# A change to a kernel

A Trainium2 kernel in raw Bass. Each change is traced through the code before it is run; then its result is given, and at the end why.

## The inputs

From the reference program:

~~~python
D_MODEL = 1024
BATCH = 1
SEQ = 1024
DEPTH = 1
DEC_BATCH = 8
DEC_SEQ = 1
PAST_LEN = 4096
PAGE_SIZE = 128
N_META = 16
SSD_HEADS = 8
SSD_HEAD_DIM = 64
SSD_WIDTH = SSD_HEADS * SSD_HEAD_DIM
SSD_GROUPS = 2
D_STATE = 64
CONV_W = 4
CONV_DIM = SSD_WIDTH + 2 * SSD_GROUPS * D_STATE
SSD_CHUNK = 128
MLA_HEADS = 8
QK_NOPE = 64
QK_ROPE = 32
QK_DIM = QK_NOPE + QK_ROPE
V_DIM = 64
MLA_WIDTH = MLA_HEADS * V_DIM
Q_LORA = 384
KV_LORA = 256
ROPE_THETA = 10000.0
Q_BLOCK = 128
ATTN_SCALE = QK_DIM ** -0.5
D_FF = -(-8 * D_MODEL // (3 * 256)) * 256
EPS = 1e-6
IN_COLS = SSD_WIDTH + CONV_DIM + SSD_HEADS + Q_LORA + KV_LORA + QK_ROPE
IN_SPLITS = (SSD_WIDTH, SSD_WIDTH + CONV_DIM, SSD_WIDTH + CONV_DIM + SSD_HEADS,
             SSD_WIDTH + CONV_DIM + SSD_HEADS + Q_LORA, IN_COLS - QK_ROPE)
kernel_name = 'hybrid_ssd_mla_meta_decoder_step'
~~~

The reference program's inputs, by name, type and shape:

~~~text
x_prompt: float32 [1, 1024, 1024]
x_sample: float32 [8, 1, 1024]
cache_kv_latent: float32 [1, 320, 128, 256]
cache_k_rope: float32 [1, 320, 128, 32]
state_conv: float32 [1, 8, 3, 768]
state_ssm: float32 [1, 8, 8, 64, 64]
page_table: int32 [8, 32]
meta_tokens: float32 [16, 1024]
attn_norm_g: float32 [1, 1024]
w_in: float32 [1, 1024, 1960]
conv_w: float32 [1, 4, 768]
conv_b: float32 [1, 768]
dt_bias: float32 [1, 8]
a_log: float32 [1, 8]
d_skip: float32 [1, 8]
ssd_norm_g: float32 [1, 512]
q_norm_g: float32 [1, 384]
w_uq: float32 [1, 384, 768]
kv_norm_g: float32 [1, 256]
w_ukv: float32 [1, 256, 1024]
q_head_g_nope: float32 [1, 64]
q_head_g_rope: float32 [1, 16]
k_head_g_nope: float32 [1, 64]
k_head_g_rope: float32 [1, 16]
mla_out_g: float32 [1, 512]
w_out: float32 [1, 1024, 1024]
ffn_norm_g: float32 [1, 1024]
w_gate: float32 [1, 1024, 2816]
w_up: float32 [1, 1024, 2816]
w_down: float32 [1, 2816, 1024]
~~~

## The kernel

This version passes the check below. Parts that the changes do not touch are left out, as marked.

~~~python
import math
from contextlib import ExitStack
import concourse.bass as bass
from concourse import mybir
F32 = mybir.dt.float32
F32R = mybir.dt.float32r
I32 = mybir.dt.int32
ALU = mybir.AluOpType
ACT = mybir.ActivationFunctionType
AXX = mybir.AxisListType.X
RMAX = bass.bass_isa.ReduceOp.max
ds = bass.ds
P = 128
D = 1024
KD = D // P
META = 16
SEQ = 1024
T = META + SEQ
NS = 8
TOK = T + NS
NT = SEQ // P
ODD = META + NS
SH, SP_, SN, SG = 8, 64, 64, 2
SW = SH * SP_
CONV = SW + 2 * SG * SN
CT = CONV // P
H, NOPE, ROPE, VD = 8, 64, 32, 64
# ... lines 28 to 39 left out
KM = (SW + H * VD) // P
# ... lines 41 to 46 left out
    def __init__(self, sem, name):
        self.sem, self.name, self.base, self.n, self.loop = sem, name, 0, 0, None
# ... lines 49 to 64 left out
def bc(ap, n, axis):
    shape = list(ap.shape)
    shape.insert(axis, n)
    return ap.unsqueeze(axis).to_broadcast(shape)
def by_head(ap, width):
    return ap.rearrange("p (h d) -> p h d", d=width)
def tiles_block(nc, a, s):
    ctx = ExitStack()
    sb = lambda name, shape: ctx.enter_context(nc.sbuf_tensor("t_" + name, shape, F32))
    sems = []
    def sem(name):
        sems.append(nc.alloc_semaphore("t_" + name))
        return sems[-1]
    ps = ctx.enter_context(nc.psum_tensor("t_ps", [P, 8, 512], F32))
# ... lines 79 to 90 left out
    ident = sb("ident", [P, P])
    upper = sb("upper", [P, P])
    ones = sb("ones", [P, P])
    mhalf = sb("mhalf", [P, 2 * H])
    eps = sb("eps", [P, 2 * H])
# ... lines 96 to 100 left out
    raw = [sb(f"raw{i}", [P, CT, 3 + P]) for i in range(2)]
# ... lines 102 to 147 left out
    weights = [sem(f"weights{i}") for i in range(KD)]
# ... lines 149 to 162 left out
    S = {n: sem(n) for n in names}
# ... lines 164 to 168 left out
    dve_steps = Steps(sem("dve_steps"), "dve")
    pool_steps = Steps(sem("pool_steps"), "pool")
    def out(ins, name):
        ins.then_inc(S[name], 1)
    def rows(t):
        return ODD if isinstance(t, int) and t == 0 else P
# ... lines 175 to 284 left out
    def _(pool):
        def rstd(dst, src):
            pool_steps(pool, pool.tensor_tensor(out=src, in0=src, in1=eps[0:src.shape[0], 0:src.shape[1]], op=ALU.add))
            return pool.tensor_tensor(out=dst, in0=src, in1=mhalf[0:src.shape[0], 0:src.shape[1]], op=ALU.pow)
# ... lines 289 to 293 left out
        pool_steps(pool, pool.affine_select(out=ident[:, :], in_=ident[:, :], compare_op=ALU.not_equal, fill=1.0,
                                            base=0, pattern=[[-1, P]], channel_multiplier=1))
# ... lines 296 to 322 left out
        def iteration(t, p, ahead):
            R = rows(t)
            C = META if R == ODD else P
# ... lines 326 to 375 left out
    def _(act):
# ... lines 377 to 433 left out
        def iteration(t, c, p, ahead, after_it):
            R = rows(t)
            C = META if R == ODD else P
# ... lines 437 to 473 left out
            up = ps[0:R, 6:8, :].rearrange("p b (h d) -> p b h d", d=NOPE + VD)
# ... lines 475 to 479 left out
            out(act.activation(junk_kr[0:R, :], kr[0:R, :], ACT.Square, scale=QK ** -0.5,
                               accum_out=stq[0:R, 4 * H:4 * H + 1]), "kr_squared")
# ... lines 482 to 486 left out
            for g in range(SG):
                w = SW // SG
                ins = act.activation(junk_y[0:C, g * w:(g + 1) * w], y[0:C, g * w:(g + 1) * w], ACT.Square,
                                     scale=w ** -0.5, accum_out=sty[0:C, g:g + 1])
# ... lines 491 to 511 left out
    def _(dve):
# ... lines 513 to 530 left out
        dve_steps(dve, dve.tensor_tensor(out=gqk[:, :], in0=gqk[:, :], in1=gk[:, :], op=ALU.mult))
# ... lines 532 to 534 left out
        def convolve(t, p):
            R = rows(t)
            odd = R == ODD
            C = META if odd else P
# ... lines 539 to 542 left out
            for kk in range(4):
                for j in range(CT):
                    parts = [(0, C, raw[p][:, j, kk:kk + C])]
                    if odd:
                        own = raw[p][:, j, 3 + META:3 + ODD] if kk == 3 else sT[:, j, 0:CW0].rearrange("p (b k) -> p b k", k=3)[:, :, kk]
# ... lines 548 to 560 left out
        def iteration(t, p, ahead, after_it):
            R = rows(t)
            odd = R == ODD
            C = META if odd else P
# ... lines 565 to 661 left out
    def _(pe):
# ... lines 663 to 700 left out
        def iteration(t, p, ahead, after_it):
            R = rows(t)
            C = META if R == ODD else P
# ... lines 704 to 808 left out
class Regions:
    def __init__(self, nc, ctx):
        arena = lambda name, size: Arena(nc, ctx, name, size)
        self.n_hi = arena("n_hi", KD * (SEQ + NS))
        self.n_lo = arena("n_lo", H * T)
        self.w_hi = arena("w_hi", KM * D)
        self.w_lo = arena("w_lo", H * T)
        self.rows = arena("rows", 2 * KD * P)
        sb = lambda name, shape: ctx.enter_context(nc.sbuf_tensor("r_" + name, shape, F32))
        self.mix_g, self.ffn_g, self.mhalf, self.eps = sb("mix_g", [P, KM]), sb("ffn_g", [P, KD]), sb("mhalf", [P, 2]), sb("eps", [P, 2])
        self.ident = self.w_lo.views(KM * D)("ident", [P, P])
class Arena:
    def __init__(self, nc, ctx, name, size):
        self.nc, self.size = nc, size
        ctx.enter_context(nc.sbuf_tensor("r_" + name, [P, size], F32))
        self.base = nc.sbuf_base - 4 * size
    def views(self, at=0):
        def view(name, shape, dt=F32):
            nonlocal at
            begin, at = at, at + (math.prod(shape[1:]) + 7) // 8 * 8
            assert at <= self.size, (name, at, self.size)
            return self.nc.alloc_sbuf_tensor_at(name, shape, dt, offset=self.base + 4 * begin)
        return view
class OutWeights:
    def __init__(self, nc, ctx, regions):
        sem = lambda name: ctx.enter_context(nc.semaphore("w_" + name))
        self.raw = regions.w_lo.views()("w_raw", [P, KM, D])
        self.hi, self.lo = regions.w_hi.views()("w_hi", [P, KM, D], F32R), regions.w_lo.views()("w_lo", [P, KM, D], F32R)
# ... lines 837 to 842 stand in the diff
    def load_rows(self, sp, s, i, t):
        R, row, att_row = (NS, T, SEQ) if t == 0 else (P, (t - 1) * P + META, (t - 1) * P)
        sp.dma_start(self.ys[i % 2][0:R, :], s["ys"][row:row + R, :]).then_inc(self.rows_loaded[i % 2], 16)
        sp.dma_start(self.at[i % 2][0:R, :], s["att"][att_row:att_row + R, :]).then_inc(self.rows_loaded[i % 2], 16)
    def high(self, act, k):
        act.activation(self.hi[:, k, :], self.raw[:, k, :], ACT.Copy).then_inc(self.hi_done, 1)
# ... lines 849 to 855 stand in the diff
        sem = lambda name: ctx.enter_context(nc.semaphore("p_" + name))
        self.a, self.s = a, s
        self.ids = sb("ids", [1, NS * NPG], I32)
        self.latn = [region.views()(f"p_latn{i}", [P, NPG, KL]) for i, region in enumerate((regions.w_hi, regions.n_hi))]
        self.krn = [sb(f"krn{i}", [P, NPG, ROPE]) for i in range(2)]
        self.wk = sb("wk", [P, 2, H * NOPE])
        self.qn = sb("qn", [NOPE, H, NS])
        self.qr = sb("qr", [P, H, NS])
        self.ids_loaded, self.w_loaded = sem("ids_loaded"), sem("w_loaded")
        self.lat_loaded = [[sem(f"lat_loaded{i}{g}") for g in range(NG)] for i in range(2)]
# ... lines 866 to 875 left out
    def load(self, sp, b, p):
        for pg in range(NPG):
            with sp.register(f"page{b}_{pg}") as reg:
                sp.reg_load(reg, self.ids[0:1, ds(b * NPG + pg, 1)])
                page = sp.snap(reg, min_val=0, max_val=self.a["cache_kv_latent"].shape[1] - 1)
                for dst, src in ((self.latn, "cache_kv_latent"), (self.krn, "cache_k_rope")):
                    sp.dma_start(dst[p][:, pg, :],
                                 self.a[src][0, ds(page, 1), :, :].rearrange("o t d -> (o t) d")).then_inc(
                                     self.lat_loaded[p][pg // GP], 16)
def attention_block(nc, s, pages, regions):
    ctx = ExitStack()
    sb = lambda name, shape, dt=F32: ctx.enter_context(nc.sbuf_tensor("a_" + name, shape, dt))
    sem = lambda name: ctx.enter_context(nc.semaphore("a_" + name))
    HT = 4
    QT = 32
# ... lines 891 to 896 left out
    K = len(units)
# ... lines 898 to 902 left out
    for t in range(NT):
        own = [n for n in range(K) if units[n][0] == t]
# ... lines 905 to 909 left out
    ps = ctx.enter_context(nc.psum_tensor("a_ps", [P, 8, 512], F32))
# ... lines 911 to 926 left out
    ident = sb("ident", [P, P])
    loaded = [sem(f"loaded{t}") for t in range(5)]
    load_of = [0, 1, 2, 3, 3] + [4] * (NT - 4)
    loads = [3 * 16 * load_of.count(i) for i in range(5)]
    consts, scores_ready, max_ready, exp_done = [
        sem(n) for n in ("consts", "scores_ready", "max_ready", "exp_done")]
    turned = [sem("turned_for_dve"), sem("turned_for_act")]
    copied = [sem("copied_by_dve"), sem("copied_by_act")]
    o_ready, att_done, att_stored = sem("o_ready"), sem("att_done"), sem("att_stored")
    oT_copied, back_ready = sem("oT_copied"), sem("back_ready")
    dve_steps = Steps(sem("dve_steps"), "attention dve")
    pool_steps = Steps(consts, "attention constants")
# ... lines 939 to 946 left out
    def places(n):
        t, heads = units[n]
        W = (t + 1) * P
# ... lines 950 to 965 left out
    def _(sp):
        for t in range(NT + 1):
            cols = slice(t * P, min(T, (t + 1) * P))
            n = cols.stop - cols.start
            sp.dma_start(k[:, :, cols], s["kT"][:, :, cols].rearrange("h d t -> d h t")).then_inc(loaded[load_of[t]], 16)
            sp.dma_start(q[:, :, cols], s["qT"][:, :, cols].rearrange("h d t -> d h t")).then_inc(loaded[load_of[t]], 16)
            sp.dma_start(v[0:n, t, :], s["v"][cols, :]).then_inc(loaded[load_of[t]], 16)
# ... lines 973 to 987 left out
    def _(pool):
        pool_steps(pool, pool.memset(ident[:, :], 0.0))
        pool_steps(pool, pool.affine_select(out=ident[:, :], in_=ident[:, :], compare_op=ALU.not_equal, fill=1.0,
                                            base=0, pattern=[[-1, P]], channel_multiplier=1))
        pool_steps(pool, pool.memset(mask[:, :], 0.0))
        pool_steps(pool, pool.affine_select(out=mask[:, :], in_=mask[:, :], compare_op=ALU.is_ge, fill=NEG,
                                            base=0, pattern=[[-1, P]], channel_multiplier=1))
        pool_steps(pool, pool.memset(tmask[:, :], 0.0))
        for j in range(HT):
            own = slice(j * QT, (j + 1) * QT)
# ... lines 998 to 1001 left out
    def _(dve):
        def maximum(n):
            m = mx[n % 4]
            dve.wait_ge(scores_ready, n + 1)
            if not is_tail(n):
# ... lines 1007 to 1012 left out
                own = src[:, :, W - P:W]
                dve_steps(dve, dve.tensor_tensor(out=own, in0=own, in1=bc(mask[:, :], nh, 1), op=ALU.add))
            else:
                nh = 1
                lo = 1536 * (n % 2)
                own = flat[:, lo + SEQ:lo + T]
# ... lines 1019 to 1029 left out
        def finish(j):
# ... lines 1031 to 1035 left out
            dve.tensor_tensor(out=by_head(att[:, t, cols], VD), in0=by_head(ps[:, BACK_BANK, 0:len(heads) * VD], VD),
                              in1=bc(l, VD, 2), op=ALU.mult).then_inc(att_done, 1)
        def finish_tail(n):
# ... lines 1039 to 1041 left out
            dve.wait_ge(o_ready, outputs_before(n) + 1)
# ... lines 1043 to 1056 left out
    def _(act):
        def exps(n):
# ... lines 1059 to 1065 left out
            else:
                u, lo = tails.index(n), 1536 * (n % 2)
                ins = act.activation(prob[n % 2][:, :], flat[:, lo:lo + T], ACT.Exp, bias=nmx[n % 4][:, 0:1], scale=SCALE,
                                     accum_out=ltail[:, u:u + 1])
            ins.then_inc(exp_done, 1)
        def copy_second(n):
            act.wait_ge(turned[1], n + 1)
            w = len(blocks_of(n)[1]) * P if not is_tail(n) else 4 * P
            act.activation(pt[1][pt_slot(n)][:, :, :].rearrange("p b r -> p (b r)")[:, 0:w], ps[:, 7, 0:w], ACT.Copy).then_inc(copied[1], 1)
        def keep_turned_output(j):
            w = len(heads_of(j)) // 2
            act.wait_ge(o_ready, outputs_before(jobs[j][-1]) + 1)
            if j >= 4:
                act.wait_ge(back_ready, j - 3)
            act.activation(oT[j % 4][:, 0:w, :], ps[:, O_BANK, 0:w * P].rearrange("p (w r) -> p w r", r=P),
                           ACT.Copy).then_inc(oT_copied, 1)
# ... lines 1082 to 1089 left out
    def _(pe):
        def scores(n):
            if n >= 2:
                pe.wait_ge(exp_done, n - 1)
            if not is_tail(n):
                t, heads = units[n]
                at, W = places(n)
                if n == first_unit[t]:
                    pe.wait_ge(loaded[load_of[t]], loads[load_of[t]])
# ... lines 1099 to 1103 left out
            else:
                u = tails.index(n)
                lo = 1536 * (n % 2)
                pe.wait_ge(loaded[load_of[NT]], loads[load_of[NT]])
# ... lines 1108 to 1191 left out
class Decode:
    def __init__(self, nc, ctx, a, s, ps, pages, regions):
        sem = lambda name: ctx.enter_context(nc.semaphore("s_" + name))
        tail = regions.n_lo.views()
        self.HP = HP = 32
        self.a, self.s, self.ps, self.latn, self.ident = a, s, ps, pages.latn, regions.ident
        self.prob = tail("s_b_prob", [P, NPG, HP])
        self.ssq = [tail(f"s_b_ssq{i}", [P, NPG, H]) for i in range(2)]
        self.sraw = [tail(f"s_b_sraw{i}", [P, NPG, H]) for i in range(2)]
        self.rs, self.krs = tail("s_b_rs", [P, NPG, H]), tail("s_b_krs", [P, NPG])
        self.scs = [tail(f"s_b_scs{i}", [P, P]) for i in range(2)]
        self.mxp, self.mx8, self.mxd = tail("s_b_mxp", [P, H]), tail("s_b_mx8", [H, 1]), tail("s_b_mxd", [H, H])
        self.lp, self.ol, self.oLT = tail("s_b_lp", [P, H]), tail("s_b_ol", [P, KL]), tail("s_b_oLT", [P, 2, H, NS])
        self.m_all, self.l_all = tail("s_b_m_all", [1, NS * H]), tail("s_b_l_all", [1, NS * H])
        self.ones8, self.ones, self.sel = tail("s_b_ones8", [H, P]), tail("s_b_ones", [P, 1]), tail("s_b_sel", [P, H])
        self.wv = tail("s_b_wv", [P, 2, H * VD])
        self.q1, self.k1 = tail("s_b_q1", [NS, H, QK]), tail("s_b_k1", [NS, H, QK])
        self.gq, self.gk = tail("s_b_gq", [NS, QK]), tail("s_b_gk", [NS, QK])
        self.v1, self.oup = tail("s_b_v1", [NS, H * VD]), tail("s_b_oup", [NS, H * VD])
        self.mg = tail("s_b_mg", [NS, 10, H])
        self.yn, self.zn = tail("s_b_yn", [NS, SW]), tail("s_b_zn", [NS, SW])
        self.new_loaded, self.ml_moved, self.stored = sem("new_loaded"), sem("ml_moved"), sem("stored")
        names = """consts wk_hi_done wk_lo_done h_done l_done sum_done ln_done wkT_ready wkT_copied qabs_ready qabs_copied qrope_copied qab_ready t_ready tc_ready
    tc_copied k_ready sq_done red_done sc_ready sc_copied scT_ready sraw_done krsq_done krs_done ssq_done rs_ready
    f2_done mxT_ready mxd_ready mxa_ready f3_done prob_ready lp_ready o_ready ol_copied oT_ready oT_copied up_ready
    merge_in merge_exp att_done
    dec_done xd_done u_done h1_done hc_done sy_done y_gated y_squared y_rstd y_normed m_saved""".split()
        self.S = {n: sem(n) for n in names}
        self.pool_steps, self.dve_steps = Steps(sem("pool_steps"), "samples pool"), Steps(sem("dve_steps"), "samples dve")
    def out(self, ins, name):
        ins.then_inc(self.S[name], 1)
# ... lines 1223 to 1244 left out
    def store(self, sp):
        sp.wait_ge(self.S["att_done"], 1)
        sp.dma_start(self.s["att"][SEQ:SEQ + NS, :], self.oup[:, :]).then_inc(self.stored, 16)
    def rstd(self, act, b, p):
        act.wait_ge(self.S["ssq_done"], b + 1)
        self.out(act.activation(self.rs[:, :, :], self.ssq[p][:, :, :], ACT.Ln), "ln_done")
        act.wait_ge(self.S["ln_done"], b + 1)
        self.out(act.activation(self.rs[:, :, :], self.rs[:, :, :], ACT.Exp, scale=-0.5), "rs_ready")
    def exponents(self, act, b, p):
        act.wait_ge(self.S["f3_done"], b + 1)
        act.wait_ge(self.S["o_ready"], b + 1)
        self.out(act.activation(self.prob[:, :, 0:H], self.sraw[p][:, :, :], ACT.Exp, scale=SCALE), "prob_ready")
    def save_ol(self, act, b):
        act.wait_ge(self.S["o_ready"], b + 2)
# ... lines 1259 to 1264 left out
        self.out(act.activation(pair, pair, ACT.Exp, scale=SCALE), "merge_exp")
# ... lines 1266 to 1270 left out
        S, ps, ssq, sraw, rs, steps = self.S, self.ps, self.ssq[p], self.sraw[p], self.rs, self.dve_steps
# ... lines 1272 to 1310 left out
    def merge(self, dve):
        S, steps, row = self.S, self.dve_steps, lambda i: self.mg[:, i, :]
# ... lines 1313 to 1323 left out
        dve.wait_ge(S["up_ready"], 1)
# ... lines 1325 to 1353 left out
    def up(self, pe):
# ... lines 1355 to 1361 left out
def samples_block(nc, a, s, pages, regions, weights, d):
    ctx = ExitStack()
    sb = lambda name, shape, dt=F32: ctx.enter_context(nc.sbuf_tensor("s_b_" + name, shape, dt))
    sem = lambda name: ctx.enter_context(nc.semaphore("s_" + name))
    HP = d.HP
    BH = NS * SH
    ps = d.ps
# ... lines 1369 to 1383 left out
    ident, mhalf, eps = regions.ident, regions.mhalf, regions.eps
# ... lines 1385 to 1393 left out
    S, pool_steps, dve_steps = d.S, d.pool_steps, d.dve_steps
# ... lines 1395 to 1401 left out
    def _(sp):
# ... lines 1403 to 1414 left out
        for m in range(1, NS // 2):
            for p in range(2):
                b = m * 2 + p
                sp.wait_ge(S["o_ready"], b)
                sp.wait_ge(ids_loaded, 16)
                pages.load(sp, b, p)
                if b == 2:
                    sp.wait_ge(S["sy_done"], 1)
                    sp.wait_ge(y_stored, 16)
                    for k in range(KM):
                        sp.dma_start(weights.raw[:, k, :], a["w_out"][0, k * P:(k + 1) * P, :]).then_inc(weights.loaded, 16)
                if b == 3:
# ... lines 1427 to 1429 left out
                    for k in range(KM):
                        src = a["ssd_norm_g"] if k < KM // 2 else a["mla_out_g"]
                        c = k % (KM // 2) * P
                        sp.dma_start(regions.mix_g[:, k:k + 1], src[0, c:c + P].unsqueeze(1)).then_inc(weights.gains_loaded, 16)
                    sp.dma_start(regions.ffn_g[:, :], a["ffn_norm_g"][0].rearrange("(k p) -> p k", p=P)).then_inc(weights.gains_loaded, 16)
# ... lines 1435 to 1440 left out
    def _(act):
# ... lines 1442 to 1447 left out
        for j in range(GP):
            own = slice(j * ROPE, (j + 1) * ROPE)
# ... lines 1450 to 1459 left out
        def slot(b, p, g, ahead, behind):
# ... lines 1461 to 1465 left out
            for j in range(GP):
# ... lines 1467 to 1471 left out
                if b == NS - 1 and (g, j) in HIGH_AFTER:
                    weights.high(act, HIGH_AFTER[g, j])
            act.wait_ge(S["sc_ready"], gg + 1)
            out(act.activation(scs[g % 2][:, :], ps[:, 5, 0:P], ACT.Copy), "sc_copied")
            if behind and g == 0:
# ... lines 1477 to 1483 stand in the diff
                    weights.high(act, 3 * (g - 5) + k)
        high_parts(0, 0)
# ... lines 1486 to 1494 left out
        for g in range(NG):
            slot(NS - 1, 1, g, g + 1 < NG, True)
            if g == 3:
                act.wait_ge(S["y_gated"], 1)
                for gr in range(SG):
                    w = SW // SG
                    ins = act.activation(yj[:, gr * w:(gr + 1) * w], yn[:, gr * w:(gr + 1) * w], ACT.Square,
                                         scale=w ** -0.5, accum_out=ysm[:, gr:gr + 1])
                out(ins, "y_squared")
    @block.gpsimd
    def _(pool):
# ... lines 1506 to 1512 left out
        pool.memset(d.ones[:, :], 1.0).then_inc(S["o_ready"], 1)
        pool.memset(mhalf[:, :], -0.5).then_inc(S["oT_ready"], 1)
        pool.memset(eps[:, :], EPS).then_inc(S["oT_copied"], 1)
# ... lines 1516 to 1530 left out
        def slot(b, p, g, ahead, behind):
            if ahead:
                whole(*following(b, g))
# ... lines 1534 to 1540 stand in the diff
            "wk_lo_done")
        whole(0, 0)
# ... lines 1543 to 1575 left out
    def _(dve):
# ... lines 1577 to 1594 left out
        def slot(b, p, g, ahead, behind):
# ... lines 1596 to 1601 left out
            for j in range(GP):
                dve.wait_ge(S["sq_done"], gg * GP + j + 1)
                out(dve.tensor_reduce(ssq[p][:, GP * g + j, :], by_head(ksq[j % 2][:, :], NOPE), AXX, ALU.add), "red_done")
            if g > 0:
                d.keep_scores(dve, b, p, g - 1)
            if behind and g in (1, 2, 3, 4):
# ... lines 1608 to 1615 stand in the diff
                take_query(b + 1, 1 - p)
        dve.wait_ge(S["qabs_ready"], 1)
# ... lines 1618 to 1656 left out
    def _(pe):
# ... lines 1658 to 1731 left out
                for g in range(NG):
                    slot(b, p, g, True, True)
# ... lines 1734 to 1743 stand in the diff
    ps = d.ps
    AW = H * VD
    LAST = NT
    mix_g, ffn_g, mhalf, eps, ident = regions.mix_g, regions.ffn_g, regions.mhalf, regions.eps, regions.ident
# ... lines 1748 to 1755 stand in the diff
    st_at = [sb(f"st_at{i}", [P, 2]) for i in range(2)]
    x_loaded = [sem(f"x_loaded{i}") for i in range(2)]
    names = """at_squared at_rstd at_normed ysT_ready atT_ready mv0_ready mv1_ready mix_hi_done mix_lo_done
    o_ready h_done h_squared h_rstd n_ready nTa_ready nTb_ready nTa_copied nTb_copied""".split()
    S = {x: sem(x) for x in names}
    pool_steps, dve_steps = Steps(sem("pool_steps"), "mixing pool"), Steps(sem("dve_steps"), "mixing dve")
    block = ctx.enter_context(nc.Block())
    def out(ins, name):
        ins.then_inc(S[name], 1)
# ... lines 1765 to 1769 left out
    def rows(i):
        return NS if i == LAST else P
    def rows_loaded(eng, i):
        eng.wait_ge(weights.rows_loaded[i % 2], (i // 2 + 1) * 32)
    @block.sync
    def _(sp):
        sp.dma_start(h[:, 1, :], a["x_prompt"][0, 0:P, :]).then_inc(x_loaded[0], 16)
        sp.dma_start(h[:, 2:NT + 1, :], a["x_prompt"][0, P:SEQ, :].rearrange("(t p) d -> p t d", p=P)).then_inc(x_loaded[1], 16)
        sp.dma_start(h[0:NS, 0, :], a["x_sample"].rearrange("b s d -> (b s) d")).then_inc(x_loaded[1], 16)
        for i in range(2, NT + 1):
# ... lines 1780 to 1783 left out
            if i == LAST:
                sp.wait_ge(d.stored, 32)
# ... lines 1786 to 1792 stand in the diff
            pool_steps(pool, pool.tensor_tensor(out=buf[0:R, 0:1], in0=buf[0:R, 0:1], in1=eps[0:R, 0:1], op=ALU.add))
            return pool.tensor_tensor(out=buf[0:R, 1:2], in0=buf[0:R, 0:1], in1=mhalf[0:R, 0:1], op=ALU.pow)
# ... lines 1795 to 1797 left out
        def low_parts(i):
            R = rows(i)
            for j in range(2):
                pool.wait_ge(S["mix_hi_done"], i * 2 + j + 1)
                out(pool.tensor_tensor(out=mix_lo[i % 2][:, 4 * j:4 * j + 4, 0:R], in0=mv[j][:, :, 0:R],
# ... lines 1803 to 1808 stand in the diff
            if i < LAST:
# ... lines 1810 to 1817 stand in the diff
            R = rows(i)
            after(act, "at_squared", i)
            rows_loaded(act, i)
            after(act, "at_rstd", i - 1)
            out(act.activation(junk[0:R, :], at[i % 2][0:R, :], ACT.Square, scale=AW ** -0.5,
                               accum_out=st_at[i % 2][0:R, 0:1]), "at_squared")
        def high_parts(i):
            R = rows(i)
            for j in range(2):
                act.wait_ge(S[f"mv{j}_ready"], i + 1)
                out(act.activation(mix_hi[i % 2][:, 4 * j:4 * j + 4, 0:R], mv[j][:, :, 0:R], ACT.Copy), "mix_hi_done")
# ... lines 1829 to 1834 stand in the diff
            if i == 1:
                d.save_ol(act, NS - 1)
            if i < LAST:
                high_parts(i + 1)
            if i < LAST - 1:
                att_square(i + 2)
            if i == 0:
# ... lines 1842 to 1847 stand in the diff
                               accum_out=st[i % 2][0:R, 0:1]), "h_squared")
    @block.vector
    def _(dve):
# ... lines 1851 to 1861 left out
        def residual(i):
            R = rows(i)
            if i < 2:
                dve.wait_ge(x_loaded[i], 16 + 16 * i)
            dve.wait_ge(S["o_ready"], i + 1)
            rows_ = h[0:R, tile(i), :].rearrange("p (c n) -> p c n", c=2)
            out(dve.tensor_tensor(out=rows_, in0=ps[0:R, 2 + 2 * (i % 2):4 + 2 * (i % 2), :], in1=rows_, op=ALU.add), "h_done")
        def normed(i):
            R = rows(i)
# ... lines 1871 to 1877 stand in the diff
                                      in1=bc(ffn_g[:, 4 * j:4 * j + 4], R, 2), op=ALU.mult), name + "_copied")
            dve.wait_ge(S["nTb_copied"], i + 1)
            for j in range(2):
                ins = dve.tensor_scalar(nT_hi[:, 4 * j:4 * j + 4, col:col + R], nv[j][:, :, 0:R], 1.0, None, ALU.mult)
            dve_steps(dve, ins)
            for j in range(2):
                ins = dve.tensor_tensor(out=nT_lo[:, 4 * j:4 * j + 4, col:col + R], in0=nv[j][:, :, 0:R],
                                        in1=nT_hi[:, 4 * j:4 * j + 4, col:col + R].bitcast(F32), op=ALU.subtract)
            if i == 0:
                dve_steps(dve, ins)
        d.keep_scores(dve, NS - 1, 1, NG - 1)
        d.finish(dve, NS - 1, 1, 0)
        dve.wait_ge(weights.gains_loaded, 16 * (KM + 1))
# ... lines 1891 to 1896 stand in the diff
        d.finish(dve, NS - 1, 1, 2)
        weights.low(dve, 7)
# ... lines 1899 to 1911 left out
        for i in range(2, NT + 1):
# ... lines 1913 to 1915 left out
            if i < LAST:
                for j in range(2):
                    keep_mix(i + 1, j)
# ... lines 1919 to 1927 stand in the diff
            R = rows(i)
            rows_loaded(pe, i)
# ... lines 1930 to 1940 left out
        def turn_norms(i):
            R = rows(i)
            pe.wait_ge(S["n_ready"], i + 1)
            for j, name in enumerate(("nTa", "nTb")):
                after(pe, name + "_copied", i)
                for k in range(4):
                    ins = pe.transpose(ps[:, 6 + j, k * P:k * P + R], n[i % 2][0:R, (4 * j + k) * P:(4 * j + k + 1) * P],
                                       ident[0:R, 0:R])
                out(ins, name + "_ready")
# ... lines 1950 to 1968 left out
        def project(i):
            R = rows(i)
            after(pe, "h_done", i - 1)
            for k in range(KM):
                between(i, k)
# ... lines 1974 to 1980 stand in the diff
                        ins = pe.matmul(ps[0:R, 2 + 2 * (i % 2) + c, :], m[i % 2][:, k, 0:R], w[:, k, cols],
                                        start=(k == 0 and w is weights.hi and m is mix_hi),
                                        stop=(k == KM - 1 and m is mix_lo))
            out(ins, "o_ready")
        d.scores_back(pe, NS - 1, NG - 1)
        turn_ssd(0)
# ... lines 1987 to 1995 stand in the diff
    KF = FF // P
    PARTS = KF // 2
    COLS = SEQ + NS
    NC = 3
    W = COLS // NC
# ... lines 2001 to 2021 stand in the diff
    block = ctx.enter_context(nc.Block())
    def out(ins, name):
        ins.then_inc(S[name], 1)
    def known(t):
        return isinstance(t, int)
# ... lines 2027 to 2034 left out
                steps.end((end - 1) // 2)
    @block.sync
# ... lines 2037 to 2045 stand in the diff
                sp.wait_ge(S["wd_lo_done"], i)
                sp.wait_ge(S["down_ready"], (i - 1) * TILES + 1)
            sp.dma_start(wd_raw[:, :, :], a["w_down"][0, ds(row, 2 * P), :].rearrange("(j p) d -> p j d", p=P)).then_inc(wd_loaded, 16)
# ... lines 2049 to 2061 left out
        sp.wait_ge(y_stored, 16 * TILES)
    @block.gpsimd
# ... lines 2064 to 2072 stand in the diff
                if not (known(f) and f == KF - 1):
                    low_up(f + 1, 1 - fi)
                if fi == 1:
                    pool.wait_ge(S["wd_hi_done"], i + 1)
                    out(pool.tensor_tensor(out=wd_lo[:, :, :], in0=wd_raw[:, :, :], in1=wd_hi[:, :, :].bitcast(F32),
                                           op=ALU.subtract), "wd_lo_done")
                for c in range(NC):
                    cols = slice(c * W, (c + 1) * W)
                    pool.wait_ge(S["hid_hi_done"], f * NC + c + 1)
                    out(pool.tensor_tensor(out=hid_lo[q][:, fi, cols], in0=e[c][:, :], in1=hid_hi[q][:, fi, cols].bitcast(F32),
# ... lines 2083 to 2089 stand in the diff
        for j in range(4):
            pool_steps(pool, pool.affine_select(out=sum_s[:, j % 2, :], in_=sum_s[:, j % 2, :], compare_op=ALU.not_equal,
# ... lines 2092 to 2097 left out
    def _(act):
        def high_up(f, p):
            act.wait_ge(gu_loaded, (f + 1) * 32)
# ... lines 2101 to 2107 stand in the diff
                if not (known(f) and f == KF - 1):
                    high_up(f + 1, 1 - fi)
                for c in range(NC):
                    cols = slice(c * W, (c + 1) * W)
                    act.wait_ge(S["gate_ready"], f * NC + c + 1)
                    if not (known(f) and f == 0):
                        act.wait_ge(S["hid_lo_done"], f * NC + c - 2)
# ... lines 2115 to 2117 left out
                    if fi == 1 and c == 0:
                        act.wait_ge(wd_loaded, (i + 1) * 16)
                        if not (known(i) and i == 0):
                            act.wait_ge(S["down_ready"], i * TILES)
# ... lines 2122 to 2128 stand in the diff
    @block.vector
    def _(dve):
        def add_down(i, q):
            for t in range(TILES):
# ... lines 2133 to 2139 left out
                if known(i) and i == PARTS - 1 and t == 3:
                    dve.wait_ge(S["sample_ready"], 1)
                    rows_ = h[0:NS, 0, :].rearrange("p (c n) -> p c n", c=2)
                    out(dve.tensor_tensor(out=rows_, in0=ps[0:NS, 0:2, :], in1=rows_, op=ALU.add), "sample_done")
                rows_ = h[0:R, t, :].rearrange("p (c n) -> p c n", c=2)
                bank = 4 + 2 * ((q + t) % 2)
                out(dve.tensor_tensor(out=rows_, in0=ps[0:R, bank:bank + 2, :], in1=rows_, op=ALU.add), "h_added")
        def part(i, q):
            for fi in range(2):
# ... lines 2149 to 2151 left out
                for c in range(NC):
                    bank = 2 * ((fi + c) % 2)
                    dve.wait_ge(S["exp_done"], f * NC + c + 1)
# ... lines 2155 to 2157 left out
                    dve.wait_ge(S["up_ready"], f * NC + c + 1)
                    out(dve.tensor_tensor(out=e[c][:, :], in0=ps[:, bank + 1, 0:W], in1=e[c][:, :], op=ALU.mult), "v_ready")
                    if c == NC - 1:
# ... lines 2161 to 2166 stand in the diff
    def _(pe):
        def hidden(f, fi):
            for c in range(NC):
                cols = slice(c * W, (c + 1) * W)
# ... lines 2171 to 2179 stand in the diff
                                            start=(k == 0 and w is gu_hi and x is nT_hi), stop=(k == KD - 1 and w is gu_lo))
                    out(ins, name)
        def down(i, q):
# ... lines 2183 to 2191 left out
            pe.wait_ge(S["wd_lo_done"], i + 1)
            pe.wait_ge(S["hid_lo_done"], (i + 1) * 2 * NC)
            for t in range(1, TILES):
                R, col = P, (t - 1) * P
# ... lines 2196 to 2216 left out
def program(nc, a):
# ... lines 2218 to 2223 left out
    with nc.allow_non_contiguous_dma(reason="small vectors into columns"):
        tiles_block(nc, a, s)
        with ExitStack() as kept, ExitStack() as both:
            regions = Regions(nc, kept)
            weights = OutWeights(nc, kept, regions)
            with ExitStack() as early:
                pages = Pages(nc, early, a, s, regions)
                attention_block(nc, s, pages, regions)
# ... lines 2232 to 2245 stand in the diff
    ("k_rope_prompt", (1, 1, T, ROPE)), ("conv_prompt", (1, 1, 3, CONV)), ("ssm_prompt", (1, 1, SH, SP_, SN)),
    ("kv_latent_sample", (1, NS, 1, KL)), ("k_rope_sample", (1, NS, 1, ROPE)), ("conv_sample", (1, NS, 3, CONV)),
# ... lines 2248 to 2272 left out
~~~

## The check

Each version is built for the chip and then run in the instruction-level simulator with its race detector on. The run must end, and the outputs must be finite and agree with the reference within bounds. A version can fail by a data race, a semaphore race, a deadlock, NaN or inf, wrong values, a read of memory that it has not written, or a refusal by the build. The simulator fills memory that was never written with NaN and refuses most reads of bytes that still belong to an earlier tile.

## Change 1, to the kernel above

~~~diff
--- before.py
+++ after.py
@@ -837,6 +837,7 @@
         rows = regions.rows.views()
         self.ys = [rows(f"m_ys{i}", [P, SW]) for i in range(2)]
         self.at = [rows(f"m_at{i}", [P, H * VD]) for i in range(2)]
+        self.lo_by_pool, self.lo_by_dve = (0, 1, 2, 4, 6), (3, 5, 7)
         self.loaded, self.hi_done, self.gains_loaded = sem("loaded"), sem("hi_done"), sem("gains_loaded")
         self.lo_done = [sem(f"lo_done{i}") for i in range(2)]
         self.rows_loaded = [sem(f"rows_loaded{i}") for i in range(2)]
@@ -849,7 +850,10 @@
     def low(self, eng, k):
         eng.wait_ge(self.hi_done, k + 1)
         eng.tensor_tensor(out=self.lo[:, k, :], in0=self.raw[:, k, :], in1=self.hi[:, k, :].bitcast(F32),
-                          op=ALU.subtract).then_inc(self.lo_done[k % 2], 1)
+                          op=ALU.subtract).then_inc(self.lo_done[k in self.lo_by_dve], 1)
+    def wait_low(self, pe, k):
+        own = self.lo_by_dve if k in self.lo_by_dve else self.lo_by_pool
+        pe.wait_ge(self.lo_done[k in self.lo_by_dve], own.index(k) + 1)
 class Pages:
     def __init__(self, nc, ctx, a, s, regions):
         sb = lambda name, shape, dt=F32: ctx.enter_context(nc.sbuf_tensor("p_" + name, shape, dt))
@@ -1477,7 +1481,7 @@
                 d.rstd(act, b - 1, 1 - p)
             if behind and g == 5:
                 d.save_ol(act, b - 1)
-            if b == NS - 1 and g >= 5:
+            if b == NS - 1 and g in (5, 6):
                 if g == 5:
                     act.wait_ge(weights.loaded, 16 * KM)
                 for k in range(2):
@@ -1534,7 +1538,7 @@
             if g == (NG - 4 if b == NS - 1 else NG - 2):
                 rope_squares(b, p)
             if b == NS - 1 and g in (6, 7):
-                for k in (0,) if g == 6 else (2, 4):
+                for k in (0,) if g == 6 else (1, 2):
                     weights.low(pool, k)
         pool.wait_ge(S["wk_hi_done"], 1)
         out(pool.tensor_tensor(out=wk_lo[:, :, :], in0=wk[:, :, :], in1=wk_hi[:, :, :].bitcast(F32), op=ALU.subtract),
@@ -1608,8 +1612,6 @@
                 d.finish(dve, b - 1, 1 - p, g)
             if g == (NG - 2 if b == NS - 1 else NG - 1):
                 rope_sums(b)
-            if b == NS - 1 and g >= 6:
-                weights.low(dve, 1 if g == 6 else 3)
             if b == NS - 2 and g >= 5:
                 d.new_scores(dve, g - 5)
             if g == 6 and not (isinstance(b, int) and b == NS - 1):
@@ -1734,10 +1736,27 @@
         for g in range(NG):
             slot(NS - 1, 1, g, g + 1 < NG, True)
     ctx.close()
-def load_gate_up(sp, a, gu_raw, gu_loaded, col):
-    for j, w in enumerate(("w_gate", "w_up")):
-        sp.dma_start(gu_raw[:, j, :, :], a[w][0, :, ds(col, P)].rearrange("(k p) c -> p k c", p=P)).then_inc(gu_loaded, 16)
-def mixing_block(nc, a, s, h, nT_hi, nT_lo, gu_raw, gu_loaded, regions, weights, d):
+class UpWeights:
+    def __init__(self, nc, ctx, regions):
+        sem = lambda name: ctx.enter_context(nc.semaphore("u_" + name))
+        self.halves = Arena(nc, ctx, "halves", 4 * KM * P)
+        at_first, at_second = self.halves.views(), regions.w_hi.views()
+        self.raw = regions.rows.views()("gu_raw", [P, 2, KD, P])
+        self.hi, self.lo = [], []
+        for i, view in enumerate((at_first, at_second)):
+            self.hi.append(view(f"f_gu_hi{i}", [P, 2, KD, P], F32R))
+            self.lo.append(view(f"f_gu_lo{i}", [P, 2, KD, P], F32R))
+        self.loaded, self.hi_done, self.lo_done = sem("loaded"), sem("hi_done"), sem("lo_done")
+    def load(self, sp, a, col):
+        for j, w in enumerate(("w_gate", "w_up")):
+            sp.dma_start(self.raw[:, j, :, :], a[w][0, :, ds(col, P)].rearrange("(k p) c -> p k c", p=P)).then_inc(self.loaded, 16)
+    def high(self, act, f, p, j):
+        act.activation(self.hi[p][:, j, :, :], self.raw[:, j, :, :], ACT.Copy).then_inc(self.hi_done, 1)
+    def low(self, pool, f, p, j):
+        pool.wait_ge(self.hi_done, f * 2 + j + 1)
+        pool.tensor_tensor(out=self.lo[p][:, j, :, :], in0=self.raw[:, j, :, :], in1=self.hi[p][:, j, :, :].bitcast(F32),
+                           op=ALU.subtract).then_inc(self.lo_done, 1)
+def mixing_block(nc, a, s, h, nT_hi, nT_lo, up, regions, weights, d):
     ctx = ExitStack()
     sb = lambda name, shape, dt=F32: ctx.enter_context(nc.sbuf_tensor("m_" + name, shape, dt))
     sem = lambda name: ctx.enter_context(nc.semaphore("m_" + name))
@@ -1748,8 +1767,9 @@
     ys, at = weights.ys, weights.at
     junk = sb("junk", [P, AW])
     mv = [sb(f"mv{i}", [P, KM // 2, P]) for i in range(2)]
-    mix_hi = [sb(f"mix_hi{i}", [P, KM, P], F32R) for i in range(2)]
-    mix_lo = [sb(f"mix_lo{i}", [P, KM, P], F32R) for i in range(2)]
+    at_halves = up.halves.views()
+    mix_hi = [at_halves(f"m_mix_hi{i}", [P, KM, P], F32R) for i in (1, 0)][::-1]
+    mix_lo = [at_halves(f"m_mix_lo{i}", [P, KM, P], F32R) for i in (1, 0)][::-1]
     n = [sb(f"n{i}", [P, D]) for i in range(2)]
     nv = [sb(f"nv{i}", [P, KD // 2, P]) for i in range(2)]
     st = [sb(f"st{i}", [P, 2]) for i in range(2)]
@@ -1786,7 +1806,7 @@
             sp.wait_ge(S["atT_ready"], i - 1)
             weights.load_rows(sp, s, i, tile(i))
         sp.wait_ge(S["atT_ready"], NT + 1)
-        load_gate_up(sp, a, gu_raw, gu_loaded, 0)
+        up.load(sp, a, 0)
     @block.gpsimd
     def _(pool):
         def rstd(buf, R):
@@ -1803,6 +1823,7 @@
                                        in1=mix_hi[i % 2][:, 4 * j:4 * j + 4, 0:R].bitcast(F32), op=ALU.subtract), "mix_lo_done")
         att_rstd(0)
         low_parts(0)
+        weights.low(pool, 4)
         att_rstd(1)
         weights.low(pool, 6)
         for i in range(NT + 1):
@@ -1810,8 +1831,10 @@
                 low_parts(i + 1)
             if i < LAST - 1:
                 att_rstd(i + 2)
-            pool.wait_ge(S["h_squared"], i + 1)
-            out(rstd(st[i % 2], rows(i)), "h_rstd")
+            if i < LAST:
+                pool.wait_ge(S["h_squared"], i + 1)
+                out(rstd(st[i % 2], rows(i)), "h_rstd")
+        up.low(pool, 0, 0, 0)
     @block.scalar
     def _(act):
         def att_square(i):
@@ -1829,6 +1852,8 @@
         att_square(0)
         d.rstd(act, NS - 1, 1)
         high_parts(0)
+        weights.high(act, 6)
+        weights.high(act, 7)
         att_square(1)
         for i in range(NT + 1):
             R = rows(i)
@@ -1842,6 +1867,11 @@
                 d.exponents(act, NS - 1, 1)
             if i == 1:
                 d.merge_exponents(act)
+            if i == LAST:
+                act.wait_ge(up.loaded, 32)
+                act.wait_ge(S["o_ready"], LAST)
+                up.high(act, 0, 0, 0)
+                continue
             after(act, "nTb_ready", i - 1)
             act.wait_ge(S["h_done"], i + 1)
             out(act.activation(n[i % 2][0:R, :], h[0:R, tile(i), :], ACT.Square, scale=D ** -0.5,
@@ -1871,7 +1901,7 @@
             dve.wait_ge(S["h_rstd"], i + 1)
             out(dve.tensor_scalar(n[i % 2][0:R, :], h[0:R, tile(i), :], st[i % 2][0:R, 1:2], None, ALU.mult), "n_ready")
         def keep_norms(i):
-            R, col = (NS, SEQ) if i == LAST else (P, i * P)
+            R, col = P, i * P
             for j, name in enumerate(("nTa", "nTb")):
                 dve.wait_ge(S[name + "_ready"], i + 1)
                 out(dve.tensor_tensor(out=nv[j][:, :, 0:R], in0=ps[:, 6 + j, :].rearrange("p (k r) -> p k r", k=4)[:, :, 0:R],
@@ -1891,6 +1921,7 @@
         keep_mix(0, 0)
         scale_att(0)
         keep_mix(0, 1)
+        weights.low(dve, 3)
         d.finish(dve, NS - 1, 1, 1)
         weights.low(dve, 5)
         scale_att(1)
@@ -1919,9 +1950,8 @@
             if i == 2:
                 keep_norms(0)
             keep_norms(i - 1)
-            residual(i)
-        normed(LAST)
-        keep_norms(LAST)
+            if i < LAST:
+                residual(i)
     @block.tensor
     def _(pe):
         def turn_ssd(i):
@@ -1974,7 +2004,7 @@
                 if k % 4 == 0:
                     pe.wait_ge(S["mix_lo_done"], i * 2 + k // 4 + 1)
                 if i == 0:
-                    pe.wait_ge(weights.lo_done[k % 2], k // 2 + 1)
+                    weights.wait_low(pe, k)
                 for c in range(2):
                     cols = slice(c * 512, (c + 1) * 512)
                     for m, w in ((mix_hi, weights.hi), (mix_hi, weights.lo), (mix_lo, weights.hi)):
@@ -1987,9 +2017,8 @@
         turn_att(0)
         for i in range(NT + 1):
             project(i)
-        turn_norms(LAST)
     ctx.close()
-def ffn_block(nc, a, h, nT_hi, nT_lo, gu_raw, gu_loaded, regions):
+def ffn_block(nc, a, h, nT_hi, nT_lo, up, regions):
     ctx = ExitStack()
     sb = lambda name, shape, dt=F32: ctx.enter_context(nc.sbuf_tensor("f_" + name, shape, dt))
     sem = lambda name: ctx.enter_context(nc.semaphore("f_" + name))
@@ -2001,21 +2030,22 @@
     TILES = NT + 1
     ps = ctx.enter_context(nc.psum_tensor("f_ps", [P, 8, 512], F32))
     start = sb("start", [P, 2])
-    up_parts, hid_parts = regions.w_hi.views(), regions.w_lo.views()
-    gu_hi = [up_parts(f"f_gu_hi{i}", [P, 2, KD, P], F32R) for i in range(2)]
-    gu_lo = [up_parts(f"f_gu_lo{i}", [P, 2, KD, P], F32R) for i in range(2)]
+    down_parts, hid_parts = regions.w_hi.views(4 * KD * P), regions.w_lo.views()
+    gu_hi, gu_lo, gu_loaded = up.hi, up.lo, up.loaded
     wd_raw = sb("wd_raw", [P, 2, D])
-    wd_hi = sb("wd_hi", [P, 2, D], F32R)
-    wd_lo = sb("wd_lo", [P, 2, D], F32R)
+    wd_hi, wd_lo = down_parts("f_wd_hi", [P, 2, D], F32R), down_parts("f_wd_lo", [P, 2, D], F32R)
     e = [sb(f"e{i}", [P, W]) for i in range(NC)]
     hid_hi = [hid_parts(f"f_hid_hi{i}", [P, 2, COLS], F32R) for i in range(2)]
     hid_lo = [hid_parts(f"f_hid_lo{i}", [P, 2, COLS], F32R) for i in range(2)]
     CG = 32
+    at_last = regions.w_lo.views(3 * 2 * COLS)
+    n_s, nv_s = at_last("f_n_s", [NS, D]), at_last("f_nv_s", [P, KD, NS])
+    st_s = sb("st_s", [NS, 2])
     hid_s = [sb(f"hid_s{i}", [P, 2, CG]) for i in range(2)]
     acc_s = sb("acc_s", [P, 512])
     sum_s = sb("sum_s", [P, 2, NS])
     wd_loaded, y_stored = sem("wd_loaded"), sem("y_stored")
-    names = """gu_hi_done gu_lo_done wd_hi_done wd_lo_done gate_ready up_ready exp_done v_ready hid_hi_done hid_lo_done
+    names = """h_s_done s_squared s_rstd s_normed s_turned s_kept nT_s_done wd_hi_done wd_lo_done gate_ready up_ready exp_done v_ready hid_hi_done hid_lo_done
     down_ready h_added consts hid_s_done sample_ready sample_done""".split()
     S = {x: sem(x) for x in names}
     dve_steps, pool_steps = Steps(sem("dve_steps"), "ffn dve"), Steps(sem("pool_steps"), "ffn pool")
@@ -2037,9 +2067,9 @@
     def _(sp):
         def load_up(f):
             col = f * P if known(f) else sp.snap(f * P)
-            sp.wait_ge(S["gu_lo_done"], f * 2)
+            sp.wait_ge(up.lo_done, f * 2)
             sp.wait_ge(wd_loaded, 16)
-            load_gate_up(sp, a, gu_raw, gu_loaded, col)
+            up.load(sp, a, col)
         def load_down(i):
             row = i * 2 * P if known(i) else sp.snap(i * 2 * P)
             if not (known(i) and i == 0):
@@ -2064,9 +2094,7 @@
     def _(pool):
         def low_up(f, p):
             for j in range(2):
-                pool.wait_ge(S["gu_hi_done"], f * 2 + j + 1)
-                out(pool.tensor_tensor(out=gu_lo[p][:, j, :, :], in0=gu_raw[:, j, :, :],
-                                       in1=gu_hi[p][:, j, :, :].bitcast(F32), op=ALU.subtract), "gu_lo_done")
+                up.low(pool, f, p, j)
         def part(i, q):
             for fi in range(2):
                 f = i * 2 + fi
@@ -2083,7 +2111,10 @@
                                            op=ALU.subtract), "hid_lo_done")
         pool.memset(start[:, 0:1], 0.0).then_inc(S["h_added"], 1)
         pool.memset(start[:, 1:2], 0.0).then_inc(S["h_added"], 1)
-        low_up(0, 0)
+        up.low(pool, 0, 0, 1)
+        pool.wait_ge(S["s_squared"], 1)
+        pool_steps(pool, pool.tensor_tensor(out=st_s[:, 0:1], in0=st_s[:, 0:1], in1=regions.eps[0:NS, 0:1], op=ALU.add))
+        out(pool.tensor_tensor(out=st_s[:, 1:2], in0=st_s[:, 0:1], in1=regions.mhalf[0:NS, 0:1], op=ALU.pow), "s_rstd")
         for i in range(2):
             pool.memset(hid_s[i][:, :, :], 0.0)
         pool_steps(pool, pool.memset(sum_s[:, :, :], 0.0))
@@ -2101,7 +2132,7 @@
             if not (known(f) and f < 2):
                 act.wait_ge(S["up_ready"], (f - 1) * NC)
             for j in range(2):
-                out(act.activation(gu_hi[p][:, j, :, :], gu_raw[:, j, :, :], ACT.Copy), "gu_hi_done")
+                up.high(act, f, p, j)
         def part(i, q):
             for fi in range(2):
                 f = i * 2 + fi
@@ -2122,7 +2153,9 @@
                         out(act.activation(wd_hi[:, :, :], wd_raw[:, :, :], ACT.Copy), "wd_hi_done")
                     act.wait_ge(S["v_ready"], f * NC + c + 1)
                     out(act.activation(hid_hi[q][:, fi, cols], e[c][:, :], ACT.Copy), "hid_hi_done")
-        high_up(0, 0)
+        up.high(act, 0, 0, 1)
+        act.wait_ge(S["h_s_done"], 1)
+        out(act.activation(n_s[:, :], h[0:NS, 0, :], ACT.Square, scale=D ** -0.5, accum_out=st_s[:, 0:1]), "s_squared")
         parts_in_loop(act, part, PARTS - 2)
         part(PARTS - 2, 1)
         part(PARTS - 1, 0)
@@ -2161,6 +2194,17 @@
                         dve.wait_ge(S["consts"], 1)
                         dve.wait_ge(S["v_ready"], f * NC + c + 1)
                         out(dve.tensor_scalar(hid_s[q][:, fi, 0:NS], e[c][:, W - NS:W], 1.0, None, ALU.mult), "hid_s_done")
+        rows_ = h[0:NS, 0, :].rearrange("p (c n) -> p c n", c=2)
+        out(dve.tensor_tensor(out=rows_, in0=ps[0:NS, 2:4, :], in1=rows_, op=ALU.add), "h_s_done")
+        dve.wait_ge(S["s_rstd"], 1)
+        out(dve.tensor_scalar(n_s[:, :], h[0:NS, 0, :], st_s[:, 1:2], None, ALU.mult), "s_normed")
+        dve.wait_ge(S["s_turned"], 1)
+        out(dve.tensor_tensor(out=nv_s[:, :, :], in0=ps[:, 6, 0:KD * NS].rearrange("p (k r) -> p k r", k=KD),
+                              in1=bc(regions.ffn_g[:, :], NS, 2), op=ALU.mult), "s_kept")
+        dve.wait_ge(S["s_kept"], 1)
+        dve_steps(dve, dve.tensor_scalar(nT_hi[:, :, SEQ:SEQ + NS], nv_s[:, :, :], 1.0, None, ALU.mult))
+        out(dve.tensor_tensor(out=nT_lo[:, :, SEQ:SEQ + NS], in0=nv_s[:, :, :], in1=nT_hi[:, :, SEQ:SEQ + NS].bitcast(F32),
+                              op=ALU.subtract), "nT_s_done")
         parts_in_loop(dve, part, PARTS, dve_steps, 4 * 3 * NC)
         add_down(PARTS - 1, 0)
     @block.tensor
@@ -2171,9 +2215,16 @@
                 bank = 2 * ((fi + c) % 2)
                 if not (known(f) and f * NC + c < 2):
                     pe.wait_ge(S["v_ready"], f * NC + c - 1)
+                if known(f) and f == 0 and c == 1:
+                    pe.wait_ge(S["s_normed"], 1)
+                    for k in range(KD):
+                        ins = pe.transpose(ps[:, 6, k * NS:(k + 1) * NS], n_s[:, k * P:(k + 1) * P], regions.ident[0:NS, 0:NS])
+                    out(ins, "s_turned")
+                if known(f) and f == 0 and c == NC - 1:
+                    pe.wait_ge(S["nT_s_done"], 1)
                 for j, name in enumerate(("gate_ready", "up_ready")):
                     if c == 0:
-                        pe.wait_ge(S["gu_lo_done"], f * 2 + j + 1)
+                        pe.wait_ge(up.lo_done, f * 2 + j + 1)
                     for k in range(KD):
                         for w, x in ((gu_hi, nT_hi), (gu_hi, nT_lo), (gu_lo, nT_hi)):
                             ins = pe.matmul(ps[:, bank + j, 0:W], w[fi][:, j, k, :], x[:, k, cols],
@@ -2232,14 +2283,13 @@
                 ps = both.enter_context(nc.psum_tensor("sm_ps", [P, 8, 512], F32))
                 d = Decode(nc, both, a, s, ps, pages, regions)
                 samples_block(nc, a, s, pages, regions, weights, d)
+            up = UpWeights(nc, kept, regions)
             h = kept.enter_context(nc.sbuf_tensor("h", [P, NT + 1, D], F32))
-            gu_loaded = kept.enter_context(nc.semaphore("gu_loaded"))
             nT_hi, nT_lo = (region.views()(name, [P, KD, SEQ + NS], F32R)
                             for name, region in (("nT_hi", regions.n_hi), ("nT_lo", regions.n_lo)))
-            gu_raw = regions.rows.views()("gu_raw", [P, 2, KD, P])
-            mixing_block(nc, a, s, h, nT_hi, nT_lo, gu_raw, gu_loaded, regions, weights, d)
+            mixing_block(nc, a, s, h, nT_hi, nT_lo, up, regions, weights, d)
             both.close()
-            ffn_block(nc, a, h, nT_hi, nT_lo, gu_raw, gu_loaded, regions)
+            ffn_block(nc, a, h, nT_hi, nT_lo, up, regions)
     return s
 _OUTS = [
     ("y_prompt", (1, SEQ, D)), ("y_sample", (NS, 1, D)), ("kv_latent_prompt", (1, 1, T, KL)),
~~~

### Trace

1. The diff, in order.
- `OutWeights`: `lo_by_pool` (0,1,2,4,6) and `lo_by_dve` (3,5,7). `lo_done` is indexed by engine, with a new `wait_low`.
- Samples act: the loop of `high` calls runs only at g 5 and 6. Pool: `low` 0, 1, 2. DVE: two `low` calls removed.
- `UpWeights`: arena `halves`, `gu_raw` in `rows`, `gu_hi/lo[1]` in `w_hi`, semaphores `loaded`, `hi_done`, `lo_done`.
- Mixing: `mix_hi/lo` move into `halves`. `low` 3 (DVE) and 4 (pool), and `high` 6 and 7, are added. The sample tile's residual, norm and turn are removed. The first half of `gu` is converted here.
- FFN: `wd_hi/lo` in `w_hi`; `n_s`, `nv_s` in `w_lo`; `st_s`; sample residual from PSUM banks 2:4, norm, and turn through bank 6.
- `program`: `up` is built in `kept`; the signatures change.

2. Low parts of the output weights. Act order is 0,1 at g=5, 3,4 at g=6, then `high` 6,7 in mixing. `HIGH_AFTER`'s table is left out, but 2 and 5 are the only values missing from the list, in the untouched `HIGH_AFTER` call. Pool order is 0,1,2,4,6, giving `lo_done[0]` values 1 to 5. DVE order is 3,5,7, giving `lo_done[1]` values 1 to 3. `own.index(k) + 1` gives exactly these values. Each semaphore now has one incrementing engine, so no wait can be met by a different increment.

3. Can the moved work deadlock? Act reaches `high` 6,7 after `high_parts(0)`, which needs `keep_mix(0, 0)` and `keep_mix(0, 1)`. Both precede `low(dve,3)`. That one waits for 4 and `low(dve,5)` for 6, both supplied in samples. `low(dve,7)` waits for 8, supplied by act before `att_square(1)`. Pool's `low` 4 waits for 5, and `low` 6 for 7. No cycle appears.

4. The arenas, in elements. `halves` is 4*8*128 = 4096. The reversed lists put `mix_hi[1]` at 0, `mix_hi[0]` at 1024, `mix_lo[1]` at 2048 and `mix_lo[0]` at 3072. `gu_hi[0]` is 0:2048 and `gu_lo[0]` is 2048:4096. `w_hi` holds 4096 for `gu`, then 2048 + 2048 for `wd`, total 8192, its size.

5. Early conversion overwrites `mix_hi[1]` and `mix_lo[1]`. Does project(7) still read them? Act runs `act.wait_ge(S["o_ready"], LAST)`, value 8, met by projects 0 to 7. The Trainium skill's TensorE page says MATMULs complete in program order. Project(8) uses slot 0. Pool's `up.low(pool, 0, 0, 0)` waits `hi_done` 1, which follows that same wait. The halves do not collide.

6. Raw load and counts. `up.loaded` reaches 32 before `up.high(0,0,0)`. In FFN, j=1 makes `hi_done` 2 and `lo_done` 2. SP's load for f=1 waits `up.lo_done` 2, so `gu_raw` is not replaced early. Act's `high_up(1)` then waits 64. The numbers agree.

7. Mixing end. At i=8, DVE does `keep_norms(7)` and no residual. Pool skips `h_squared` 9, and act reaches `continue` before producing it. PE drops `turn_norms(LAST)` only. The skipped waits and increments match. The text of `between` is left out; turn_norms(7) belongs inside project(8), because the old tail turned only LAST.

8. Space. The 16384 bytes of `mix_*` move from the mixing context to `kept`, so mixing is unchanged: arenas 156928, `h` 36864, local large buffers 18432, total 212224 plus small vectors, against about 212,800. In FFN 16384 leave as `wd_hi/lo` and 16384 come in as `halves`; only `st_s` is extra. Samples closes before `halves` exists. No new peak forms.

9. `w_lo` in FFN. `views(3 * 2 * COLS)` starts at 6192; `n_s` ends at 7216 and `nv_s` at 7280. `hid_lo[1]` spans 6192:8256 and also crosses `ident` at 8192:8320. Is `ident` destroyed before the new transpose? `hid_lo[1]` belongs to part 1, while the transpose is in f=0, c=1. Part 1's writes depend on later PE results, so the transpose reads an intact `ident`.

10. Sample chain in FFN. DVE adds the residual (`h_s_done`), act squares, pool makes rstd, DVE scales (`s_normed`), PE transposes eight blocks of 8 columns to bank 6, DVE writes `nv_s`, then `nT_hi` and `nT_lo` (`nT_s_done`). PE waits for this at c=2, whose columns 688:1032 contain 1024:1032. Columns 0:344 and 344:688 do not touch them. DVE writes disjoint bytes meanwhile. Act's and pool's waits all point backwards, so no cycle.

11. Do FFN matmuls overwrite banks 2 and 3 before the residual? c=0 writes banks 0 and 1. c=1 writes 2 and 3 only after `pe.wait_ge(S["s_normed"], 1)`, which follows `h_s_done`. There is no collision with the read.

12. Who writes the bytes of that read, and under which name? The line is `in0=ps[0:NS, 2:4, :]` in `ffn_block`, where `ps` is `nc.psum_tensor("f_ps", ...)`. The data comes from project(8), written as `ps[0:R, 2 + 2 * (8 % 2) + c, :]` through `d.ps`, the tensor `sm_ps`. `both.close()` runs between the two blocks and releases `sm_ps`. The bank numbers coincide, 2 and 3, so the physical data would be right on the chip; the Trainium skill's PSUM page says nothing resets data within a process.

13. Is there any write through `f_ps` to banks 2:4 first? The first is hidden(0, 0) at c=1, which is after this read by step 11. The read is DVE's first FFN instruction, so on every schedule it takes bytes last written for a released tensor. The check refuses most reads of bytes that still belong to an earlier tile. The former code read samples' banks in mixing through one `d.ps` and read `f_ps` only after matmuls into it; this residual is the first use that crosses the release.

14. Weighing. Counts, overlays, bank order and space hold. The one fault found is the residual through `f_ps`, certain on every schedule if ownership is followed for a raw PSUM tensor as the check states. If only addresses are followed, the values are right and the version passes. The forecast is a refused read at the start of FFN.

Verdict before the run: it reads memory that it has not written, or goes out of bounds (chance of passing: 45 in 100).

### Result

The version read memory that it had not written, or went out of bounds.

~~~text
RuntimeError: Attempt to read data for psum tensor f_ps (id: 4) accessed memory that's potentially conflicting with
  - sm_ps (line 2283, 
~~~

## Why change 1 failed

Another version passed the same check. Against the failing version:

~~~diff
--- before.py
+++ after.py
@@ -2018,7 +2018,7 @@
         for i in range(NT + 1):
             project(i)
     ctx.close()
-def ffn_block(nc, a, h, nT_hi, nT_lo, up, regions):
+def ffn_block(nc, a, ps, h, nT_hi, nT_lo, up, regions):
     ctx = ExitStack()
     sb = lambda name, shape, dt=F32: ctx.enter_context(nc.sbuf_tensor("f_" + name, shape, dt))
     sem = lambda name: ctx.enter_context(nc.semaphore("f_" + name))
@@ -2028,7 +2028,6 @@
     NC = 3
     W = COLS // NC
     TILES = NT + 1
-    ps = ctx.enter_context(nc.psum_tensor("f_ps", [P, 8, 512], F32))
     start = sb("start", [P, 2])
     down_parts, hid_parts = regions.w_hi.views(4 * KD * P), regions.w_lo.views()
     gu_hi, gu_lo, gu_loaded = up.hi, up.lo, up.loaded
@@ -2280,7 +2279,7 @@
             with ExitStack() as early:
                 pages = Pages(nc, early, a, s, regions)
                 attention_block(nc, s, pages, regions)
-                ps = both.enter_context(nc.psum_tensor("sm_ps", [P, 8, 512], F32))
+                ps = kept.enter_context(nc.psum_tensor("sm_ps", [P, 8, 512], F32))
                 d = Decode(nc, both, a, s, ps, pages, regions)
                 samples_block(nc, a, s, pages, regions, weights, d)
             up = UpWeights(nc, kept, regions)
@@ -2289,7 +2288,7 @@
                             for name, region in (("nT_hi", regions.n_hi), ("nT_lo", regions.n_lo)))
             mixing_block(nc, a, s, h, nT_hi, nT_lo, up, regions, weights, d)
             both.close()
-            ffn_block(nc, a, h, nT_hi, nT_lo, up, regions)
+            ffn_block(nc, a, ps, h, nT_hi, nT_lo, up, regions)
     return s
 _OUTS = [
     ("y_prompt", (1, SEQ, D)), ("y_sample", (NS, 1, D)), ("kv_latent_prompt", (1, 1, T, KL)),
~~~

The last output projection, `project(8)`, writes banks 2 and 3 through `sm_ps`. Change 1 moves the sample tile's residual out of the mixing block, so nothing there reads what `project(8)` left in those banks. `both.close()` then releases `sm_ps`, and `ffn_block` allocates `f_ps` over the same PSUM: both have shape `[P, 8, 512]`, 16 KiB per partition, the whole memory. DVE's first FFN read, `in0=ps[0:NS, 2:4, :]`, uses `f_ps`, through which those banks were never written. PE fills them in hidden(0, 0) at c=1 only after `s_normed`, which follows this read. The rule comes from the check and the message: most reads of bytes that still belong to an earlier tensor are refused, and this DVE read through `f_ps` is one of them.

Before the change, `residual(LAST)` read through `d.ps` while `sm_ps` was live, and FFN's printed reads of `f_ps` waited for matmuls into it.

The repair allocates `sm_ps` in `kept`, passes `ps` into `ffn_block` and drops `f_ps`. This makes the lifetime true instead of hiding a bad value, since the bytes and banks are unchanged. Releasing a name emits no write in the printed code, and the skill's PSUM page says nothing resets PSUM data within a process. So only the checker is seen to object; by this reasoning a chip would have read the right data, but that was not run.

The trace in hindsight. The forecast was right. Steps 12 and 13 decided it, by following the residual's operand from `f_ps` back to `sm_ps` and showing no earlier write through `f_ps`. The arenas with `halves` recount to 39232 elements, 156928 bytes; with `h` and 18432 bytes of local buffers that is 212224. Step 9's spans 6192:8256 and 8192:8320 also hold. Step 2 rested on the left-out `HIGH_AFTER`, and step 7 on the left-out `between`. The message settles step 14's doubt: ownership of a raw PSUM tensor is tracked, not only its address. The passing version keeps the low-part split, arena overlays and sample chain, so its pass supports steps 2 to 11 in the simulator.

To carry over. When a consumer moves across a block boundary, check that the tensor name it reads through is the one the producer wrote and that its context is still open. Equal PSUM bank numbers do not satisfy the checker.
